# A change to a kernel

A Trainium2 kernel in raw Bass. Each change is traced through the code before it is run; then its result is given, and at the end why.

## The inputs

From the reference program:

~~~python
D_MODEL = 2048
BATCH = 1
SEQ = 256
DEPTH = 1
DEC_BATCH = 1
DEC_SEQ = 32
PAST_LEN = 128
CHUNK = 64
D_CONV = 1024
CONV_WIDTH = 31
N_HEADS = 16
N_KV_HEADS = 4
HEAD_DIM = 64
GROUP = N_HEADS // N_KV_HEADS
D_ATTN = N_HEADS * HEAD_DIM
KV_DIM = N_KV_HEADS * HEAD_DIM
D_MIX = D_CONV + D_ATTN
IN_COLS = 2 * D_CONV + D_ATTN + 2 * KV_DIM
ROT_DIM = HEAD_DIM // 4
ROPE_THETA = 500000.0
WINDOW = 128
WINDOW_CHUNKS = WINDOW // CHUNK
N_MEM = 256
MEM_HEADS = 4
MEM_HEAD_DIM = 128
D_MEM = MEM_HEADS * MEM_HEAD_DIM
PEER_HEADS = 8
N_KEYS = 128
N_EXPERTS = N_KEYS * N_KEYS
PEER_DK = 256
PEER_TOPK = 16
PEER_BLOCK = 256
EPS = 1e-6
NEG = -1e30
kernel_name = "hymba_conformer_swa_peer_stream_step"
~~~

The reference program's inputs, by name, type and shape:

~~~text
x_prompt: float32 [1, 256, 2048]
x_sample: float32 [1, 32, 2048]
mem_prompt: float32 [1, 256, 2048]
cache_conv: float32 [1, 1, 30, 1024]
cache_swa_k: float32 [1, 1, 128, 4, 64]
cache_swa_v: float32 [1, 1, 128, 4, 64]
cache_mem_k: float32 [1, 1, 256, 4, 128]
cache_mem_v: float32 [1, 1, 256, 4, 128]
norm_mix_g: float32 [1, 2048]
w_in: float32 [1, 2048, 3584]
conv_dw_w: float32 [1, 31, 1024]
conv_dw_b: float32 [1, 1024]
conv_ln_g: float32 [1, 1024]
conv_ln_b: float32 [1, 1024]
swa_sinks: float32 [1, 16]
w_out: float32 [1, 2048, 2048]
norm_cross_g: float32 [1, 2048]
norm_mem_g: float32 [1, 2048]
w_cq: float32 [1, 2048, 512]
w_ck: float32 [1, 2048, 512]
w_cv: float32 [1, 2048, 512]
w_co: float32 [1, 512, 2048]
norm_ffn_g: float32 [1, 2048]
peer_wq: float32 [1, 2048, 2048]
peer_subkeys: float32 [1, 8, 2, 128, 128]
peer_u: float32 [1, 16384, 2048]
peer_v: float32 [1, 16384, 2048]
norm_final_g: float32 [2048]
~~~

## The kernel

This version passes the check below. Parts that the changes do not touch are left out, as marked.

~~~python
from contextlib import ExitStack, contextmanager
import concourse.bass as bass
import numpy as np
from concourse import mybir
F32 = mybir.dt.float32
F32R = mybir.dt.float32r
U32 = mybir.dt.uint32
ALU = mybir.AluOpType
ACT = mybir.ActivationFunctionType
AX = mybir.AxisListType
ds = bass.ds
P = 128
D = 2048
DT = D // P
NP_, NS = 256, 32
N = NP_ + NS
MEM = 256
CONV = 1024
CT = CONV // P
# ... lines 20 to 24 left out
HD = 64
# ... lines 26 to 29 left out
K16 = 16
# ... lines 31 to 37 left out
RAW = 4
# ... lines 39 to 49 left out
XROW_IT, HST_IT, TURN_S = 29, 30, 1
XROW_EVAC, HST_EVAC = 4 * XROW_IT + TURN_S + 1, 4 * HST_IT + TURN_S + 1
NA = 32
NU = NP_ - NA
UNITS, HEADS = 18, 8
GROUP = P // NA
GROUPS = HEADS // GROUP
PICKS_A = GROUPS * K16
SAMPLE_UNIT, SAMPLE_PAIR = 16, 8
PAIR_ORDER = (0, 1, 4, 2, 5, 3, 6, 7, 8)
PICKS = 32
DC = D // 512
PQ_PARTS = {3: (0, 0), 4: (0, 1), 5: (1, 0), 6: (1, 1), 8: (2, 0), 9: (2, 1), 10: (3, 0), 11: (3, 1), 14: (8, 0)}
# ... lines 63 to 88 stand in the diff
BLK = 8
NBLK = 128 // BLK
C_ID, C_ONE, C_IOTA, C_ROT, C_COS, C_SIN, C_TOK = 0, 128, 256, 384, 512, 800, 1088
C_W = 1091
Q_GMIX, Q_GCROSS, Q_GMEM, Q_GFFN, Q_GFIN, Q_CW, Q_CB, Q_LG, Q_LB, Q_SINK = 0, 16, 32, 48, 64, 80, 328, 336, 344, 352
Q_W = 364
class Own:
    def __init__(self, eng, sem):
        self.eng, self.sem, self.n, self.it = eng, sem, 0, 0
    def done(self, ins, by=1):
        ins.then_inc(self.sem, by)
        self.n += by
    def wait(self, back=0):
        self.eng.wait_ge(self.sem, self.it + self.n - back)
    @contextmanager
    def loop(self, i, start, end, per):
# ... lines 105 to 108 left out
        self.n, self.it = n0 + per * (end - start), 0
# ... lines 110 to 124 left out
def cross_units():
    units = []
    for t in range(3):
        for hp in range(2):
            units.append(dict(t=t, hp=hp, rows=P if t < 2 else NS, subs=2, nk=MEM, pieces=[(0, P, 0), (P, P, 1)]))
    return units
def build(nc, dr):
    swa, cross = swa_units(), cross_units()
    ctx = ExitStack()
    with ctx:
        def sb(where, name, shape, dt=F32):
            return where.enter_context(nc.sbuf_tensor(name, shape, dt))
        def sem(name):
            return ctx.enter_context(nc.semaphore(name))
        cst = sb(ctx, "cst", [P, C_W])
        par = sb(ctx, "par", [P, Q_W])
        negsink = sb(ctx, "negsink", [P, 12])
        eps = sb(ctx, "eps", [P, 1])
        hT = sb(ctx, "hT", [P, DT, N])
        with ExitStack() as o:
# ... lines 145 to 152 stand in the diff
        with ExitStack() as o:
            memsq, memT = sb(o, "memsq", [P, DT, MEM]), sb(o, "memT", [P, DT, MEM])
        wh = sb(ctx, "wh", [P, RAW, DT, P], F32R)
        root = sb(ctx, "root", [P, N])
        rstd = sb(ctx, "rstd", [P, 2, N])
        with ExitStack() as o:
            xs = sb(o, "xs", [P, DT, NS])
        sqsum = sb(ctx, "sqsum", [P, N])
        sqt = sb(ctx, "sqt", [P, N])
        eidx = sb(ctx, "eidx", [P, PICKS], U32)
        gsp, hs, asp = sb(ctx, "gsp", [P, PICKS]), sb(ctx, "hs", [P, 2, PICKS]), sb(ctx, "asp", [P, PICKS])
        e = ExitStack()
        with e:
            mkvT = sb(e, "mkvT", [P, 8, MEM])
            mvtok = sb(e, "mvtok", [P, 2, MH * P])
            with ExitStack() as o:
# ... lines 169 to 186 left out
            with ExitStack() as o:
                sb(o, "over_B", [P, 2 * DT * N])
                with ExitStack() as o1:
                    xg = sb(o1, "xg", [P, DT, N])
                with ExitStack() as o1:
# ... lines 192 to 194 left out
                    with ExitStack() as o2:
# ... lines 196 to 198 left out
                    with ExitStack() as o2:
                        qcT = sb(o2, "qcT", [P, MH, N])
        u = ExitStack()
        with u:
            with ExitStack() as o:
                ring = sb(o, "ring", [P, 2, D])
                xrow = sb(o, "xrow", [P, D])
            stok = sb(u, "stok", [P, UNITS, 2, NKEYS])
            with ExitStack() as o:
                qp = sb(o, "qp", [P, 2, N])
# ... lines 209 to 214 stand in the diff
            tv = sb(u, "tv", [P, UNITS, K16])
            gij = sb(u, "gij", [P, 3, UNITS, K16])
            den = sb(u, "den", [P, 2])
            cell, cellf = sb(u, "cell", [P, 2, HEADS, K16], U32), sb(u, "cellf", [P, 2, K16])
            expert, gsum = sb(u, "expert", [P, 2, HEADS, K16]), sb(u, "gsum", [P, 2, HEADS, K16])
            same = sb(u, "same", [P, 2, HEADS, K16])
            own_rows, packed = sb(u, "own_rows", [P, 2, HEADS, K16], U32), sb(u, "packed", [P, 2, GROUPS, K16], U32)
            hs_a = sb(u, "hs_a", [P, 2, PICKS_A])
            blk = sb(u, "blk", [P, 2, K16], U32)
            sb(u, "over_block", [P, 1296 - 3 * 256 - 256 - 2 * PICKS_A - 2 * PICKS_A])
            hbg = sb(u, "hbg", [P, 8, NU])
            sb(u, "over_ah", [P, 8 * NA])
            v12 = sb(u, "v12", [P, 2, K16])
            i12 = sb(u, "i12", [P, 2, K16], U32)
            i12f = sb(u, "i12f", [P, 2, K16])
            cand = sb(u, "cand", [P, K16, K16])
# ... lines 231 to 236 stand in the diff
            sb(u, "over_al0", [P, 960])
            hsum = sb(u, "hsum", [P, 2, 2, NU])
            with ExitStack() as o:
                ring_a1 = sb(o, "ring_a1", [P, D])
            with ExitStack() as o:
# ... lines 242 to 248 stand in the diff
            hin, hin_a = sb(v, "hin", [P, BLK, NU]), sb(v, "hin_a", [P, BLK, NA])
            gin = sb(v, "gin", [P, BLK, NP_])
            ah = sb(v, "ah", [P, 2, BLK, NP_], F32R)
            sb(v, "over_hbg", [P, 64])
            al = sb(v, "al", [P, 2, BLK, NP_], F32R)
        acc = ctx.enter_context(nc.psum_tensor("acc", [P, 4, 512], F32))
        mis = ctx.enter_context(nc.psum_tensor("mis", [P, 4, 512], F32))
# ... lines 256 to 258 left out
        sinks = par[:, Q_SINK:Q_SINK + 12]
        banks = [[tile[:, c, :] for c in range(DC)] for tile in (acc, mis)]
        spare = hT[:].rearrange("p a n -> p (a n)")
        part3, sres = spare[0:NS, 0:D], spare[0:NS, D:2 * D]
        ssq, sroot, srstd, stmp = sqt[:, 0:16], sqt[:, 16:20], sqt[:, 20:24], sqt[:, 24:28]
        def bcast(ap, n, axis):
            return ap.unsqueeze(axis).broadcast_to(list(ap.shape[:axis]) + [n] + list(ap.shape[axis:]))
# ... lines 266 to 273 left out
        split_hi, split_lo = sem("split_hi"), sem("split_lo")
# ... lines 275 to 285 left out
        def att_sems(tag):
            names = ("score", "negmax", "prob", "norm", "turned", "turnout", "value", "valhi", "vallo")
            return {n: sem(f"{tag}_{n}") for n in names}
# ... lines 289 to 292 left out
        eidx_ready, xs_ready, xrow_turned, xrow_out = sem("eidx_ready"), sem("xs_ready"), sem("xrow_turned"), sem("xrow_out")
        pick_in = [sem("pick_in0"), sem("pick_in1")]
        dot_done, sgelu_done, sact_ready, vsum_done = sem("dot_done"), sem("sgelu_done"), sem("sact_ready"), sem("vsum_done")
        hst_turned, hst_copied, hst_out, hst_in = sem("hst_turned"), sem("hst_copied"), sem("hst_out"), sem("hst_in")
        res_turned, part_in, part_sum = sem("res_turned"), sem("part_in"), sem("part_sum")
        routed, exp_done = sem("routed"), sem("exp_done")
# ... lines 299 to 305 stand in the diff
        hg_in, prod_done, ah_done, act_ready = sem("hg_in"), sem("prod_done"), sem("ah_done"), sem("act_ready")
        pv_done, fin_in = sem("pv_done"), sem("fin_in")
        fin_sq, fin_sum, fin_root, y_ready, ys_ready = sem("fin_sq"), sem("fin_sum"), sem("fin_root"), sem("y_ready"), sem("ys_ready")
# ... lines 309 to 314 left out
        def swa_scores(k, un):
            lo, t0, g = un["lo"], un["t0"], un["g"]
            rows = slice(lo, lo + HD)
            if un["kind"] == "prompt":
                k0, nk = un["keys"]
                return [(mis[:, k % 2, 256 * j:256 * j + nk],
                         qch[rows, un["q0"] // CHUNK, t0 + 2 * j:t0 + 2 * j + 2, :].rearrange("p t q -> p (t q)"),
# ... lines 322 to 329 left out
        def swa_result(un):
            rows, t = slice(un["lo"], un["lo"] + HD), 8 + un["t0"]
# ... lines 332 to 351 left out
        def _(sp):
            sp.dma_start(par[:], dr["par"]).then_inc(par_in, 16)
# ... lines 354 to 373 left out
            for b in range(NBLK):
# ... lines 375 to 378 left out
                sp.dma_start(dr["G"][b].rearrange("p j n -> p (j n)").rearrange("p (a c) -> p a c", a=4), bcast(zero[:], 4, 1)).then_inc(zero_out, 16)
            sp.dma_start(dr["ha"].rearrange("p j n -> p (j n)").rearrange("p (a c) -> p a c", a=8), bcast(zero[:], 8, 1)).then_inc(zero_out, 16)
# ... lines 381 to 392 left out
            for n in range(120, 128):
                sp.wait_ge(slot_used, U0 + n - RAW + 1)
                sp.dma_start(raw[:, n % 4], dr["u"][n]).then_inc(raw_in[n % 4], 16)
                if n == 121:
                    sp.wait_ge(h_out, 32)
                    sp.wait_ge(routed, 1)
                    sp.wait_ge(h_a_out, 16 * PICKS_A)
# ... lines 400 to 438 left out
        def _(act):
# ... lines 440 to 443 left out
            def split(dst, src, gain):
                act.activation(dst, src, ACT.Copy, scale=gain).then_inc(split_hi, 1)
            def one(ap):
                return ap.rearrange("p a n -> p (a n)")
# ... lines 448 to 494 left out
            def attention(A, hooks):
                S, units, n = A["sems"], A["units"], len(A["units"])
                for k in range(n + 4):
# ... lines 498 to 509 left out
                    if 0 <= k - 4 < n:
                        act.wait_ge(S["value"], k - 3)
                        dh, _, src = A["result"](units[k - 4])
# ... lines 513 to 531 left out
            def ln_rootf():
                act.wait_ge(ln_var, 1)
                act.activation(root[:], acc[:, 1, 0:N], ACT.Sqrt, bias=eps[:, 0:1], scale=1.0 / CONV).then_inc(ln_root, 1)
            def conv_silu(t0, t1):
                act.wait_ge(ln_scaled, 1)
                for t in range(t0, t1):
                    act.activation(y[:, t, :], y[:, t, :], ACT.Silu, bias=par[:, Q_LB + t:Q_LB + t + 1],
                                   scale=par[:, Q_LG + t:Q_LG + t + 1]).then_inc(silu_done, 1)
            def conv_hi(t0, t1):
                for t in range(t0, t1):
                    act.wait_ge(silu_done, t + 1)
                    act.activation(xh[:, t, :], y[:, t, :], ACT.Copy).then_inc(split_hi, 1)
# ... lines 544 to 549 left out
            act.wait_ge(split_lo, DT + CT)
# ... lines 551 to 587 left out
            def normal_hi():
                for j in range(DT):
                    if j % 4 == 0:
                        act.wait_ge(xn_ready, j // 4 + 1)
                        if j < 12:
# ... lines 593 to 599 stand in the diff
                rows = slice(NS * (h % 4), NS * (h % 4) + NS)
                act.activation(stok[:, h:2 * HEADS:HEADS, s % 2, :], mis[:, s % 2, 0:2 * P].rearrange("p (t c) -> p t c", t=2), ACT.Copy)
                act.activation(stok[rows, SAMPLE_UNIT + h // 4, s % 2, :], mis[rows, s % 2, 2 * P:3 * P], ACT.Copy).then_inc(pq_out, 1)
            def softmax_exp(pair):
                act.wait_ge(top_ready, PAIR_ORDER.index(pair) + 1)
                act.activation(gij[:, 0, 2 * pair:2 * pair + 2, :], gij[:, 0, 2 * pair:2 * pair + 2, :], ACT.Exp).then_inc(exp_done, 1)
            def pack_rows(pair):
                act.wait_ge(own_ready, pair + 1)
                for h in (2 * pair, 2 * pair + 1):
                    q, a = h % GROUP, h // GROUP
                    act.dma_start(packed[NA * q:NA * q + NA, :, a, :], own_rows[P - NA:P, :, h, :]).then_inc(packed_in, 16)
# ... lines 611 to 628 left out
            def half_evac(q):
# ... lines 630 to 633 left out
                act.activation(hsum[:, q % 2], acc[:, c:c + 2, NU:2 * NU], ACT.Copy).then_inc(half_out, 1)
            act.sem_inc(gelu_done, 1)
            def row_evac(to, c, count):
                if c == 0:
                    act.wait_ge(xrow_turned, count)
                act.activation(to[:, 512 * c:512 * c + 512], mis[:, c, :], ACT.Copy).then_inc(xrow_out, 1)
            def hst_evac(s):
                if s == 0:
                    act.wait_ge(hst_turned, 1)
                act.activation(hst[0:NS, 512 * s:512 * s + 512], mis[0:NS, s, :], ACT.Copy).then_inc(hst_copied, 1)
            def four_times(count):
                act.wait_ge(xs_ready, count)
                act.activation(xs4[:], bcast(xs[:], P // NS, 2), ACT.Copy).then_inc(xs4_ready, 1)
            def gelu_a(c):
                at = slice(A_CHUNK * c, A_CHUNK * c + A_CHUNK)
                act.wait_ge(dot_a_done, A_CHUNK * c + A_CHUNK)
                act.activation(hs_a[:, 1, at], hs_a[:, 0, at], ACT.Gelu).then_inc(gelu_a_done, 1)
            def u_hook(n):
# ... lines 652 to 657 left out
                if n in PACK:
                    pack_rows(PACK[n])
                if n == 1:
                    four_times(1)
                if n == 4 * XROW_IT - 1:
# ... lines 663 to 673 stand in the diff
                    act_hi(0, 0)
            u_iteration(0, gelu=False, hook=u_hook)
            def act_hi(b, r):
# ... lines 677 to 701 left out
            def final_root(n, rows):
                act.activation(sroot[0:rows, n:n + 1], ssq[0:rows, 12 + n:13 + n], ACT.Sqrt, bias=eps[0:rows, 0:1],
                               scale=1.0 / D).then_inc(fin_root, 1)
# ... lines 705 to 715 left out
        def _(dve):
            own = Own(dve, dve_own)
            def lo_next(base, i, s, stride=4):
                n = s + AHEAD
                dve.wait_ge(hi_done, slot_no(base, i, s, stride) + AHEAD + 1)
                dve.tensor_tensor(wl[:, n % 4], raw[:, n % 4], wh[:, n % 4].bitcast(F32), ALU.subtract).then_inc(lo_done, 1)
            def slot_ready(base, i, s, stride=4):
                dve.wait_ge(slot_used, slot_no(base, i, s, stride) + 1)
            def split(dst, src, gain, hi, count):
                dve.wait_ge(split_hi, count)
                dve.scalar_tensor_tensor(dst, src, gain, hi.bitcast(F32), ALU.mult, ALU.subtract).then_inc(split_lo, 1)
            def one(ap):
                return ap.rearrange("p a n -> p (a n)")
            def norm_recip(n, src, cols=N):
# ... lines 730 to 732 left out
                own.wait(0)
                own.done(dve.tensor_scalar(t, src[:, 0:cols], 1.0 / D, EPS, ALU.mult, ALU.add))
                for _ in range(2):
                    own.wait(0)
                    own.done(dve.tensor_tensor(t, t, r, ALU.mult))
                own.wait(0)
                own.done(dve.tensor_scalar(t, t, -0.5, 1.5, ALU.mult, ALU.add))
                own.wait(0)
# ... lines 741 to 746 left out
            for t in range(DT):
                if t == 4:
                    dve.wait_ge(hi_done, 1)
                    dve.tensor_tensor(wl[:, 0], raw[:, 0], wh[:, 0].bitcast(F32), ALU.subtract).then_inc(lo_done, 1)
                split(xl[:, t, :], hT[:, t, :], par[:, Q_GMIX + t:Q_GMIX + t + 1], xh[:, t, :], t + 1)
            dve.wait_ge(hi_done, 2)
            dve.tensor_tensor(wl[:, 1], raw[:, 1], wh[:, 1].bitcast(F32), ALU.subtract).then_inc(lo_done, 1)
            def conv(ct, first, n0, n1):
                for n in range(n0, n1):
                    a = n % 2
                    if n == 31:
                        own.wait(0)
                        dve.tensor_tensor(one(y[:, ds(ct, 1), 0:NP_]), cacc[:, 0, 0:NP_], cacc[:, 1, 0:NP_], ALU.add)
                        dve.tensor_tensor(one(y[:, ds(ct, 1), NP_:N]), cacc[:, 0, S0:YW], cacc[:, 1, S0:YW], ALU.add).then_inc(conv_dve, 1)
# ... lines 761 to 763 left out
                    if n >= 2:
                        own.wait(1)
# ... lines 766 to 773 left out
            def glu_iteration(i, with_conv, first=False, last=False):
                for s in range(4):
# ... lines 776 to 780 left out
                    if s % 2 == 0:
                        if not (first and s == 0):
                            dve.wait_ge(sig_done, 2 * i + s // 2)
                        dve.tensor_tensor(gsb[:, 0, :], acc[:, s, 0:N], rstd[:, 1, :], ALU.mult).then_inc(gate_done, 1)
                        dve.wait_ge(gate_done, 2 * i + s // 2 + 1)
                        dve.sem_inc(acc_free, 1)
                    else:
# ... lines 788 to 790 left out
                        dve.tensor_tensor(one(glu[:, ds(ct, 1), HIST + S0:XW]), acc[:, s, NP_:N], gsb[:, 2, NP_:N], ALU.mult).then_inc(acc_free, 1)
# ... lines 792 to 822 left out
            def rope(n):
# ... lines 824 to 833 left out
                own.wait(0)
# ... lines 835 to 839 left out
            def attention(A, hooks):
                S, units, n = A["sems"], A["units"], len(A["units"])
                for k in range(n + 4):
# ... lines 843 to 848 left out
                    if k < n:
# ... lines 850 to 857 left out
                        own.wait(0)
                        if A is SWA:
                            c = un["sink"]
                            own.done(dve.scalar_tensor_tensor(small[:, r, 2:2 + m], small[:, r, 0:m], -A["scale"], negsink[:, c:c + m], ALU.mult, ALU.min))
                            own.wait(0)
                            dve.tensor_tensor(small[:, r, 4:4 + m], small[:, r, 2:2 + m], sinks[:, c:c + m], ALU.add).then_inc(S["negmax"], 1)
                        else:
                            dve.tensor_scalar(small[0:R, r, 2:2 + m], small[0:R, r, 0:m], -A["scale"], None, ALU.mult).then_inc(S["negmax"], 1)
                    if 0 <= k - 1 < n:
# ... lines 867 to 870 left out
                        if A is SWA:
                            own.done(dve.tensor_tensor(tot, tot, small[0:R, r, 8:8 + m], ALU.add))
                            own.wait(0)
                        own.done(dve.reciprocal(small[0:R, r, 10:10 + m], tot))
                        own.wait(0)
# ... lines 876 to 879 left out
            def ln_center():
                dve.wait_ge(ln_stat, 1)
                dve.tensor_scalar(sqt[:], acc[:, 0, 0:N], 1.0 / CONV, None, ALU.mult).then_inc(ln_mean, 1)
                dve.wait_ge(ln_mean, 1)
                dve.tensor_tensor(y[:], y[:], bcast(sqt[:], CT, 1), ALU.subtract).then_inc(ln_mean, 1)
            def ln_scale():
                dve.wait_ge(ln_root, 1)
                own.done(dve.reciprocal(sqsum[:], root[:]))
                own.wait(0)
                dve.wait_ge(ln_sq, 4)
                dve.tensor_tensor(y[:], y[:], bcast(sqsum[:], CT, 1), ALU.mult).then_inc(ln_scaled, 1)
            def conv_lo(t0, t1):
                for t in range(t0, t1):
                    dve.wait_ge(split_hi, DT + t + 1)
                    dve.tensor_tensor(xl[:, t, :], y[:, t, :], xh[:, t, :].bitcast(F32), ALU.subtract).then_inc(split_lo, 1)
# ... lines 895 to 905 left out
            def mem_evac(m):
                slot_ready(MEM0, 0, m)
                dve.tensor_tensor(mkvT[:, m, :], acc[:, 2 + m % 2, 0:MEM], rstd[:, 0, 0:MEM], ALU.mult).then_inc(acc_free, 1)
# ... lines 909 to 913 left out
            with dve.Fori(0, 4) as i:
                for s in range(4):
# ... lines 916 to 918 left out
                    dve.tensor_tensor(t, t, acc[:, s, 0:N], ALU.add).then_inc(acc_free, 1)
# ... lines 920 to 922 left out
            for s in range(4):
# ... lines 924 to 927 left out
                dve.tensor_tensor(qcT[:, s, :], acc[:, s, 0:N], rstd[:, 0, :], ALU.mult).then_inc(acc_free, 1)
            attention(CROSS, {})
            for s in range(4):
                lo_next(CO0, 0, s)
                for m in range(4 * s, 4 * s + 4):
# ... lines 933 to 936 left out
                    dve.tensor_tensor(hT[:, m, :], hT[:, m, :], acc[:, m % 4, 0:N], ALU.add).then_inc(co_free, 1)
                    dve.wait_ge(co_free, m + 1)
                    split(xl[:, m, :], hT[:, m, :], par[:, Q_GFFN + m:Q_GFFN + m + 1], xh[:, m, :], 2 * DT + CT + m + 1)
                dve.wait_ge(co_free, 4 * s + 4)
                dve.sem_inc(acc_free, 1)
            def pq(i, first):
                for s in range(4):
# ... lines 944 to 949 left out
                    if not (first and s < 2):
                        dve.wait_ge(pq_score, 4 * i + s - 1)
                    dve.tensor_tensor(qp[:, s % 2, :], acc[:, s, 0:N], rstd[:, 1, :], ALU.mult).then_inc(acc_free, 1)
# ... lines 953 to 959 stand in the diff
                dve.nop(nofuse=True)
            def route(un, part):
# ... lines 962 to 998 left out
            def u_evac(q):
# ... lines 1000 to 1004 left out
                dve.tensor_tensor(hbg[:, c:c + 2, :], acc[:, c:c + 2, 0:NU], hsum[:, q % 2], ALU.add).then_inc(acc_free, 2)
            def softmax_top(pair):
                two = slice(2 * pair, 2 * pair + 2)
                own.wait(0)
                dve.tensor_tensor(gij[:, 0, two, :], tv[:, two, :], bcast(tv[:, two, 0], K16, 2), ALU.subtract).then_inc(top_ready, 1)
            def softmax_gates(pair):
                gates = gij[:, 0, 2 * pair:2 * pair + 2, :]
                dve.wait_ge(exp_done, PAIR_ORDER.index(pair) + 1)
                own.done(dve.tensor_reduce(den[:], gates, AX.X, ALU.add))
                own.wait(0)
                own.done(dve.reciprocal(den[:], den[:]))
                own.wait(0)
                own.done(dve.tensor_tensor(gates, gates, bcast(den[:], K16, 2), ALU.mult))
            def sample_picks():
                dve.scalar_tensor_tensor(eidx[:].rearrange("p (a r) -> p a r", a=2), gij[:, 1, SAMPLE_UNIT:UNITS, :], float(NKEYS),
                                         gij[:, 2, SAMPLE_UNIT:UNITS, :], ALU.mult, ALU.add).then_inc(eidx_ready, 1)
                own.wait(0)
                own.done(dve.tensor_copy(gsp[:].rearrange("p (a r) -> p a r", a=2), gij[:, 0, SAMPLE_UNIT:UNITS, :]))
            def head_cells(pair):
# ... lines 1024 to 1028 left out
                own.wait(1)
                own.done(dve.tensor_scalar(blk[:], blk[:], 3, None, ALU.logical_shift_right))
                own.wait(1)
                own.done(dve.scalar_tensor_tensor(cellf[:], j_, float(NP_), cellf[:], ALU.mult, ALU.add))
                own.wait(0)
                dve.scalar_tensor_tensor(cell[:, t, h:h + 2], blk[:], float((P - 1) * BLK * NP_), cellf[:], ALU.mult, ALU.add).then_inc(cells_ready, 1)
                if t == 1:
                    own.done(dve.tensor_copy(own_rows[:, 0, h:h + 2], expert[:, t, h:h + 2]))
                    own.wait(0)
                    dve.tensor_scalar(own_rows[:, 1, h:h + 2], expert[:, t, h:h + 2], float(NA), cst[:, C_TOK + 2:C_TOK + 3],
                                      ALU.mult, ALU.add).then_inc(own_ready, 1)
            def gate_sum(m):
                (t, h), r = SUM_UNITS[m // K16], m % K16
                if r == 0:
                    own.wait(0)
                if m >= 2:
                    dve.wait_ge(sums_ready, m - 1)
# ... lines 1046 to 1051 stand in the diff
                dve.wait_ge(xrow_turned, 1)
                own.done(dve.tensor_tensor(xs[:], hT[:, :, NP_:N], bcast(par[:, Q_GFFN:Q_GFFN + DT], NS, 2), ALU.mult))
                own.wait(0)
                dve.tensor_tensor(xs[:], xs[:], bcast(rstd[:, 1, NP_:N], DT, 1), ALU.mult).then_inc(xs_ready, 1)
# ... lines 1056 to 1063 stand in the diff
                    dve.wait_ge(xrow_out, 8)
                dve.wait_ge(pick_in[g % 2], 16 * (g // 2 + 1))
                dve.tensor_tensor_reduce(ring[:, g % 2, :], ring[:, g % 2, :], xrow[:], 1.0, 0.0, ALU.mult, ALU.add,
# ... lines 1067 to 1070 left out
                    sample_picks()
                else:
                    head_cells(pair)
# ... lines 1074 to 1082 stand in the diff
                    if part == 0:
                        dve.wait_ge(pq_out, 2 * (un % HEADS) + 2)
                    route(un, part)
# ... lines 1086 to 1089 left out
                sums(PQ_SUMS.get(m, 0))
            def u_extras(n):
# ... lines 1092 to 1095 left out
                if n in PARTS:
                    route(*PARTS[n])
                if n in TOP:
                    softmax_top(TOP[n])
                    if TOP[n] == SAMPLE_PAIR:
                        own.wait(0)
# ... lines 1102 to 1116 left out
            def product(b):
                dve.wait_ge(hg_in, 80 * (b + 1))
                dve.tensor_tensor(gin[:, :, 0:NU], hin[:], gin[:, :, 0:NU], ALU.mult)
                dve.tensor_tensor(gin[:, :, NU:NP_], hin_a[:], gin[:, :, NU:NP_], ALU.mult).then_inc(prod_done, 1)
# ... lines 1121 to 1125 left out
            def pick_add(g):
                dve.wait_ge(pick_in[g % 2], 16 * ((PICKS + g) // 2 + 1))
                if g == 0:
# ... lines 1129 to 1131 left out
                    dve.tensor_scalar(xrow[:], ring[:, 0, :], asp[:, 0:1], None, ALU.mult).then_inc(vsum_done, 1)
                    return
                dve.wait_ge(vsum_done, g)
                dve.scalar_tensor_tensor(xrow[:], ring[:, g % 2, :], asp[:, g:g + 1], xrow[:], ALU.mult, ALU.add).then_inc(vsum_done, 1)
            def sample_sum(n):
# ... lines 1137 to 1143 left out
                if n < 4:
                    other = (sres, ring[0:NS, 0, :], ring[0:NS, 1, :], part3)[n]
                    dve.tensor_tensor(xrow[0:NS, :], xrow[0:NS, :], other, ALU.add).then_inc(part_sum, 1)
# ... lines 1147 to 1149 left out
            def final_rstd(n, rows):
# ... lines 1151 to 1154 left out
                for _ in range(2):
                    own.wait(0)
                    own.done(dve.tensor_tensor(t, t, r, ALU.mult))
                own.wait(0)
                own.done(dve.tensor_scalar(t, t, -0.5, 1.5, ALU.mult, ALU.add))
                own.wait(0)
                own.done(dve.tensor_tensor(r, r, t, ALU.mult))
                own.wait(0)
# ... lines 1163 to 1191 left out
            dve.scalar_tensor_tensor(xrow[0:NS, :], xrow[0:NS, :], srstd[0:NS, 2:3], gfb[0:NS, :], ALU.mult, ALU.mult).then_inc(ys_ready, 1)
            for n, t in enumerate((1, 0)):
                dve.wait_ge(fin_sq, DC * n + DC)
                dve.tensor_reduce(ssq[:, 12 + t:13 + t], ssq[:, DC * t:DC * t + DC], AX.X, ALU.add).then_inc(fin_sum, 1)
# ... lines 1196 to 1201 left out
        def _(pe):
            def product(out, w, mh, ml, n, before=None, freed=None):
                wr, blocks = w
                for j in range(n):
# ... lines 1206 to 1209 left out
                    pe.matmul(out, wh[:, wr, b, :], ml(j), start=False, stop=False)
                    ins = pe.matmul(out, wl[:, wr, b, :], mh(j), start=False, stop=(j == n - 1))
# ... lines 1212 to 1214 left out
            def slot(base, i, s, mh, ml, cols=N, before=None, stride=4, freed=None):
# ... lines 1216 to 1218 left out
                product(acc[:, s % 4, 0:cols], (s % 4, lambda j: j), lambda j: mh[:, j, 0:cols], lambda j: ml[:, j, 0:cols],
                        DT, before, freed).then_inc(slot_used, 1)
            def u_slot(i, s, first=False):
                g = slot_no(U0, i, s)
                pe.wait_ge(lo_done, g + 1)
                pe.wait_ge(acc_free, g + 1)
# ... lines 1225 to 1232 stand in the diff
                    n = n0 + c
                    pe.wait_ge(sq_done, n + 1)
                    for j in range(2):
                        ins = pe.matmul(mis[:, bank, 0:cols], ones, sqb[:, n % 2, j, 0:cols], start=(c == 0 and j == 0), stop=(c == 7 and j == 1))
                    ins.then_inc(sq_used, 1)
            slot(GLU0, 0, 0, xh, xl, before=lambda j: pe.wait_ge(split_lo, j + 1))
            pe.wait_ge(const_in, 16)
            squares(0, 2, N)
            for s in range(1, 4):
                slot(GLU0, 0, s, xh, xl)
            with pe.Fori(1, 4) as i:
                for s in range(4):
                    slot(GLU0, i, s, xh, xl)
# ... lines 1246 to 1318 left out
            def ln_sum():
                pe.wait_ge(rstd_done, 2)
                pe.wait_ge(ln_added, 1)
                pe.matmul(acc[:, 0, 0:N], ones, sqsum[:], start=True, stop=True).then_inc(ln_stat, 1)
# ... lines 1323 to 1344 left out
            pe.wait_ge(split_lo, DT + CT)
# ... lines 1346 to 1389 left out
            def scores(i, s, first):
# ... lines 1391 to 1397 left out
                rows = slice(NS * (h % 4), NS * (h % 4) + NS)
# ... lines 1399 to 1437 left out
            def v_iteration(i, first=False, last=False):
                for s in range(16):
# ... lines 1440 to 1445 left out
                    end = last and s == 15
# ... lines 1447 to 1457 left out
                    ins.then_inc(pv_done if end else slot_used, 1)
# ... lines 1459 to 1465 left out
        def _(pool):
            own = Own(pool, pool_own)
            def one(ap):
                return ap.rearrange("p a n -> p (a n)")
# ... lines 1470 to 1492 left out
            for t in range(1, CT - 1):
                pool.wait_ge(conv_dve, t + 1)
                if t > 1:
                    own.wait(0)
# ... lines 1497 to 1501 left out
            pool.wait_ge(conv_dve, CT)
            own.wait(0)
            pool.tensor_tensor(sqsum[:], sqsum[:], y[:, CT - 1, :], ALU.add).then_inc(ln_added, 1)
# ... lines 1505 to 1510 left out
            for c in range(1, 4):
                pool.wait_ge(ln_sq, c + 1)
                if c == 1:
                    own.done(pool.tensor_tensor(sqacc[:], sqb[:, 0], sqb[:, 1], ALU.add))
                    own.wait(0)
                    pool.sem_inc(ln_used, 2)
                else:
                    own.wait(0)
                    own.done(pool.tensor_tensor(sqacc[:], sqacc[:], sqb[:, c % 2], ALU.add))
            own.wait(0)
# ... lines 1521 to 1528 left out
            with pool.Fori(0, 4) as i, own.loop(i, 0, 4, 8):
                for s in range(4):
                    t = one(hT[:, ds(4 * i + s, 1), :])
                    pool.wait_ge(acc_free, slot_no(OUT0, i, s) + 5)
                    own.wait(0)
                    own.done(pool.tensor_tensor(sqt[:], t, t, ALU.mult))
                    own.wait(0)
                    own.done(pool.tensor_tensor(sqsum[:], sqsum[:], sqt[:], ALU.add))
            own.wait(0)
# ... lines 1538 to 1542 left out
            for m in range(DT):
                pool.wait_ge(co_free, m + 1)
                own.wait(0)
                own.done(pool.tensor_tensor(sqt[:], hT[:, m, :], hT[:, m, :], ALU.mult))
                own.wait(0)
                own.done(pool.tensor_tensor(sqsum[:], sqsum[:], sqt[:], ALU.add))
            own.wait(0)
# ... lines 1550 to 1552 left out
            for a in range(4):
                pool.tensor_tensor(xn[:, 4 * a:4 * a + 4, :], hT[:, 4 * a:4 * a + 4, 0:NP_], bcast(rstd[:, 1, 0:NP_], 4, 1), ALU.mult).then_inc(xn_ready, 1)
            def pick(g):
# ... lines 1556 to 1560 left out
                pool.indirect_dma_start(ring[:, g % 2, :], None, dr["ur" if g < PICKS else "vr"],
                                        bass.IndirectOffsetOnAxis(ap=eidx[:, k:k + 1], axis=0)).then_inc(pick_in[g % 2], 16)
            def own_pick(g):
                a, r = g // K16, g % K16
                if g == 0:
                    pool.wait_ge(pq_score, 16)
# ... lines 1567 to 1576 stand in the diff
                for g in range(A_CHUNK * c, A_CHUNK * c + A_CHUNK):
                    a, r = g // K16, g % K16
                    pool.indirect_dma_start(own_cells, bass.IndirectOffsetOnAxis(ap=packed[:, 1, a, r:r + 1], axis=0), hs_a[:, 1, g:g + 1],
                                            None).then_inc(h_a_out, 16)
            cells_of = dr["G"].rearrange("b p j n -> (b p j n)").unsqueeze(1)
            def write_cells(t, h):
                pair = 4 * (1 - t) + h // 2
                pool.wait_ge(cells_ready, PAIR_ORDER.index(pair) + 1)
# ... lines 1585 to 1592 stand in the diff
                            pool.wait_ge(sums_ready, K16 * SUM_UNITS.index((t, h)) + r + 4)
                        pool.indirect_dma_start(cells_of, to, gsum[:, t, h, r:r + 1], None).then_inc(scattered[t], 16)
                    else:
                        pool.indirect_dma_start(cells_of, to, gij[:, 0, 2 * pair + h % 2, r:r + 1], None).then_inc(scattered[t], 16)
            pool.wait_ge(zero_out, 16 * (NBLK + 1))
            for t, h in WRITES:
# ... lines 1599 to 1608 stand in the diff
            pool.wait_ge(routed, 1)
            pick(0)
            pick(1)
# ... lines 1612 to 1618 left out
            for q, to in ((1, ring[0:NS, 0, :]), (2, ring[0:NS, 1, :]), (3, part3)):
                pool.dma_start(to, xrow[NS * q:NS * q + NS, :]).then_inc(part_in, 16)
            pool.wait_ge(ys_ready, 1)
            pool.dma_start(dr["ys"], xrow[0:NS, :]).then_inc(ys_out, 16)
# ... lines 1623 to 1652 left out
def kernel(x_prompt, x_sample, mem_prompt, cache_conv, cache_swa_k, cache_swa_v, cache_mem_k, cache_mem_v,
# ... lines 1654 to 1675 left out
    par = np.concatenate(
# ... lines 1677 to 1696 left out
    dr = {n: nc.dram_tensor("in_" + n, x.shape, F32, kind="ExternalInput").ap() for n, x in host.items()}
    for n, shape in outs.items():
        dr[n] = nc.dram_tensor("out_" + n, shape, F32, kind="ExternalOutput").ap()
# ... lines 1700 to 1706 left out
    def rows(t):
# ... lines 1708 to 1716 left out
~~~

## The check

Each version is built for the chip and then run in the instruction-level simulator with its race detector on. The run must end, and the outputs must be finite and agree with the reference within bounds. A version can fail by a data race, a semaphore race, a deadlock, NaN or inf, wrong values, a read of memory that it has not written, or a refusal by the build. The simulator fills memory that was never written with NaN and refuses most reads of bytes that still belong to an earlier tile.

## Change 1, to the kernel above

~~~diff
--- before.py
+++ after.py
@@ -63,26 +63,27 @@
 PQ_TOP, PQ_EXP, PQ_GATES = {6: 0, 11: 1}, {7: 0, 12: 1}, {7: 0, 12: 1}
 PQ_PACK = {9: 0, 14: 1}
 PQ_SUMS = {12: 8, 13: 8}
-PARTS = {4: (8, 1), 8: (9, 0), 12: (9, 1), 16: (4, 0), 20: (4, 1), 24: (5, 0), 28: (5, 1), 31: (10, 0), 35: (10, 1), 38: (11, 0),
-         42: (11, 1), 45: (6, 0), 49: (6, 1), 52: (7, 0), 56: (7, 1), 60: (12, 0), 64: (12, 1), 68: (13, 0), 73: (13, 1),
-         77: (14, 0), 81: (14, 1), 85: (15, 0), 90: (15, 1), 95: (16, 0), 99: (16, 1), 103: (17, 0), 107: (17, 1)}
-TOP = {12: 4, 28: 2, 42: 5, 56: 3, 73: 6, 90: 7, 107: 8}
+PARTS = {4: (8, 1), 5: (9, 0), 7: (9, 1), 12: (4, 0), 15: (4, 1), 17: (5, 0), 20: (5, 1), 29: (10, 0), 32: (10, 1), 35: (11, 0),
+         37: (11, 1), 44: (6, 0), 47: (6, 1), 49: (7, 0), 52: (7, 1), 63: (12, 0), 65: (12, 1), 68: (13, 0), 71: (13, 1),
+         79: (14, 0), 81: (14, 1), 84: (15, 0), 87: (15, 1), 101: (16, 0), 105: (16, 1), 109: (17, 0), 113: (17, 1)}
+TOP = {7: 4, 20: 2, 37: 5, 52: 3, 71: 6, 87: 7, 113: 8}
 EXP = {n + 1: p for n, p in TOP.items()}
 GATES = {n + 2: p for n, p in TOP.items()}
-PACK = {32: 2, 60: 3}
+PACK = {24: 2, 56: 3}
 SUM_UNITS = ((1, 1), (1, 2), (1, 3), (0, 1), (1, 4), (1, 5), (0, 2), (0, 3), (1, 6), (1, 7), (0, 4), (0, 5), (0, 6), (0, 7))
-SUMS = {1: 6, 2: 6, 3: 4, 5: 6, 6: 5, 7: 5, 15: 5, 17: 5, 19: 6, 31: 4, 32: 4, 33: 4, 36: 4, 37: 4, 39: 4, 40: 4, 41: 4,
-        46: 4, 47: 4, 48: 4, 51: 4, 53: 4, 54: 4, 55: 4, 57: 4, 59: 5, 61: 5, 62: 6, 63: 5, 65: 5, 66: 6,
-        76: 4, 78: 4, 79: 4, 80: 4, 82: 4, 84: 4, 86: 4, 88: 4, 93: 8, 94: 8, 96: 8, 98: 8}
+SUMS = {0: 16, 1: 16, 11: 16, 23: 8, 24: 4, 25: 8, 27: 8, 28: 4, 41: 16, 43: 16, 55: 4, 56: 8, 57: 4, 59: 8, 60: 4, 61: 4,
+        73: 8, 74: 4, 75: 8, 76: 4, 77: 8, 89: 4, 91: 8, 93: 4, 95: 8, 97: 4, 99: 4}
+WIDE_SUMS = 3
 DOT_SLOTS = list(range(10, 71, 4)) + [78, 82, 86, 90] + list(range(92, 116, 2))
 A_DOTS = {n: g for g, n in enumerate(DOT_SLOTS)}
 A_GELUS = {24: 0, 40: 1, 56: 2, 72: 3, 92: 4, 100: 5, 108: 6, 116: 7}
 A_CHUNK = 4
 WRITES = ((1, 0), (1, 1), (1, 2), (1, 3), (0, 0), (0, 1), (1, 4), (1, 5), (0, 2), (0, 3), (1, 6), (1, 7), (0, 4), (0, 5), (0, 6), (0, 7))
-A_PICKS = {(1, 2): {2: 0, 4: 1}, (1, 3): {8: 2}, (0, 0): {8: 3}, (0, 1): {0: 4, 12: 5}, (1, 4): {0: 6, 4: 7}, (1, 5): {0: 8, 6: 9},
-           (0, 2): {0: 10, 6: 11}, (0, 3): {0: 12, 6: 13}, (1, 6): {0: 14, 6: 15}, (1, 7): {0: 16, 8: 17}, (0, 4): {2: 18, 10: 19},
-           (0, 5): {4: 20}, (0, 6): {0: 21, 4: 22, 9: 23, 13: 24}, (0, 7): {0: 25, 3: 26, 8: 27, 13: 28}}
-A_CELLS = {(0, 1): 0, (1, 5): 1, (0, 3): 2, (1, 7): 3, (0, 5): 4}
+A_PICKS = {(1, 2): {0: (0, 1, 2)}, (1, 3): {13: (3,)}, (0, 0): {9: (4,)}, (0, 1): {4: (5,)}, (1, 4): {0: (6,), 11: (7,)},
+           (1, 5): {3: (8,), 15: (9,)}, (0, 2): {0: (10,), 5: (11,)}, (0, 3): {0: (12,), 9: (13,)}, (1, 6): {0: (14,), 11: (15,)},
+           (1, 7): {3: (16,), 15: (17,)}, (0, 4): {0: (18,)}, (0, 5): {0: (19,), 10: (20,)},
+           (0, 6): {0: (21,), 4: (22,), 9: (23,), 14: (24,)}, (0, 7): {0: (25,), 5: (26,), 11: (27,)}}
+A_CELLS = {(1, 4): 0, (0, 2): 1, (1, 6): 2, (0, 4): 3, (0, 6): 4, (0, 7): 5}
 V_DOTS = {2 * n: n for n in range(PICKS)}
 V_GELU = 2 * PICKS
 V_ADDS = {V_GELU + 1 + 13 * n // 8: n for n in range(PICKS)}
@@ -145,8 +146,10 @@
             gfb = sb(o, "gfb", [P, D])
             sb(o, "over_xh", [P, DT * N - D])
             yout = sb(o, "yout", [P, 2, D])
-        xhl = sb(ctx, "xhl", [P, 2, DT, N], F32R)
-        xh, xl = xhl[:, 0], xhl[:, 1]
+        xhl = sb(ctx, "xhl", [P, DT, 2, N], F32R)
+        xh, xl = xhl[:, :, 0], xhl[:, :, 1]
+        xu = xhl[:].rearrange("p d a n -> p d (a n)")
+        xuh, xul = xu[:, :, 0:NU], xu[:, :, NU:2 * NU]
         with ExitStack() as o:
             raw = sb(o, "raw", [P, RAW, DT, P])
         wl = sb(ctx, "wl", [P, RAW, DT, P], F32R)
@@ -209,6 +212,9 @@
                 sb(o, "over_operand_C", [P, 2304])
                 skT = sb(o, "skT", [P, 16, NKEYS])
             with ExitStack() as o:
+                sb(o, "over_qp", [P, 2 * N])
+                ring_a2 = sb(o, "ring_a2", [P, D])
+            with ExitStack() as o:
                 ring_a0 = sb(o, "ring_a0", [P, D])
                 xrow_a = sb(o, "xrow_a", [P, D])
             sb(u, "over_skT", [P, 4928])
@@ -231,6 +237,8 @@
             tsel = sb(u, "tsel", [P, K16], U32)
             tab = sb(u, "tab", [P, 2, K16], U32)
             eqb = sb(u, "eqb", [P, 2, K16, K16])
+            with ExitStack() as o:
+                seq = sb(o, "seq", [P, K16 * K16 * (WIDE_SUMS + 1)])
             sb(u, "over_sun", [P, 272])
             with ExitStack() as o:
                 xn = sb(o, "xn", [P, DT, NP_])
@@ -242,7 +250,7 @@
                 xs4 = sb(o, "xs4", [P, DT, P // NS, NS])
             with ExitStack() as o:
                 hst = sb(o, "hst", [P, D])
-        ring_a = (ring_a0, ring_a1)
+        ring_a = (ring_a0, ring_a1, ring_a2)
         v = ExitStack()
         with v:
             sb(v, "over_ring", [P, 3 * D])
@@ -299,7 +307,7 @@
         zeroed, zero_out, cells_ready = sem("zeroed"), sem("zero_out"), sem("cells_ready")
         xn_ready, xn_free, sums_ready = sem("xn_ready"), sem("xn_free"), sem("sums_ready")
         xs4_ready, own_ready, packed_in = sem("xs4_ready"), sem("own_ready"), sem("packed_in")
-        pick_a_in = [sem("pick_a_in0"), sem("pick_a_in1")]
+        pick_a_in = [sem("pick_a_in0"), sem("pick_a_in1"), sem("pick_a_in2")]
         dot_a_done, gelu_a_done, h_a_out = sem("dot_a_done"), sem("gelu_a_done"), sem("h_a_out")
         scattered = [sem("scattered0"), sem("scattered1")]
         half_out, gelu_done, h_out = sem("half_out"), sem("gelu_done"), sem("h_out")
@@ -593,7 +601,7 @@
                             act.wait_ge(xn_free, j // 4 + 1)
                         else:
                             act.wait_ge(slot_used, U0)
-                    split(xh[:, j, 0:NU], xn[:, j, 0:NU], par[:, Q_GFFN + j:Q_GFFN + j + 1])
+                    split(xuh[:, j, :], xn[:, j, 0:NU], par[:, Q_GFFN + j:Q_GFFN + j + 1])
             def pq_scores(i, s):
                 act.wait_ge(pq_score, 4 * i + s + 1)
                 h = 2 * i + s // 2
@@ -663,11 +671,12 @@
                     four_times(2)
                 if 3 <= n < 7:
                     row_evac(xrow_a, n - 3, 1)
-                if XROW_EVAC <= n < XROW_EVAC + 4:
-                    row_evac(xrow, n - XROW_EVAC, 2)
-                if HST_EVAC <= n < HST_EVAC + 4:
-                    hst_evac(n - HST_EVAC)
-                if n == HST_EVAC + 4:
+                for c in (0, 1):
+                    if XROW_EVAC <= n < XROW_EVAC + 2:
+                        row_evac(xrow, 2 * (n - XROW_EVAC) + c, 2)
+                    if HST_EVAC <= n < HST_EVAC + 2:
+                        hst_evac(2 * (n - HST_EVAC) + c)
+                if n == HST_EVAC + 2:
                     act.wait_ge(hst_copied, 4)
                     act.dma_start(dr["hst"], hst[0:NS, :]).then_inc(hst_out, 16)
                 if n == 4 * 31 + 2:
@@ -953,7 +962,7 @@
                     first_heads(4 * i + s)
             def normal_lo():
                 for j in range(DT):
-                    split(xl[:, j, 0:NU], xn[:, j, 0:NU], par[:, Q_GFFN + j:Q_GFFN + j + 1], xh[:, j, 0:NU], 3 * DT + CT + j + 1)
+                    split(xul[:, j, :], xn[:, j, 0:NU], par[:, Q_GFFN + j:Q_GFFN + j + 1], xuh[:, j, :], 3 * DT + CT + j + 1)
             iota16 = iota[:, 0:K16]
             def waited(back):
                 own.wait(back)
@@ -1046,6 +1055,21 @@
                 u = HEADS * (1 - t)
                 dve.scalar_tensor_tensor(same[:, m % 2, 0:h + 1, :], expert[:, t, 0:h + 1, :], expert[:, t, h, r:r + 1], gij[:, 0, u:u + h + 1, :],
                                          ALU.is_equal, ALU.mult, accum_out=gsum[:, t, h, r:r + 1]).then_inc(sums_ready, 1)
+            def wide_sum(m):
+                t, h = SUM_UNITS[m // K16]
+                u, width = HEADS * (1 - t), K16 * (h + 1)
+                eq = seq[:, 0:K16 * width].rearrange("p (r x) -> p r x", r=K16)
+                experts, gates = one(expert[:, t, 0:h + 1, :]), one(gij[:, 0, u:u + h + 1, :])
+                if m == K16:
+                    dve.wait_ge(split_lo, 4 * DT + CT)
+                    dve.wait_ge(xs_ready, 1)
+                own.wait(0)
+                dve.wait_ge(sums_ready, m)
+                own.done(dve.tensor_tensor(eq, bcast(experts, K16, 1), bcast(expert[:, t, h, :], width, 2), ALU.is_equal))
+                own.wait(0)
+                own.done(dve.tensor_tensor(eq, eq, bcast(gates, K16, 1), ALU.mult))
+                own.wait(0)
+                dve.tensor_reduce(gsum[:, t, h, :], eq, AX.X, ALU.add).then_inc(sums_ready, K16)
             def own_x():
                 dve.tensor_tensor(xs[:], xn[:, :, NU:NP_], bcast(par[:, Q_GFFN:Q_GFFN + DT], NA, 2), ALU.mult).then_inc(xs_ready, 1)
             def sample_rows():
@@ -1056,8 +1080,8 @@
             def own_dot(g):
                 if g == 0:
                     dve.wait_ge(xrow_out, 4)
-                dve.wait_ge(pick_a_in[g % 2], 16 * (g // 2 + 1))
-                rows = ring_a[g % 2]
+                dve.wait_ge(pick_a_in[g % 3], 16 * (g // 3 + 1))
+                rows = ring_a[g % 3]
                 dve.tensor_tensor_reduce(rows[:], rows[:], xrow_a[:], 1.0, 0.0, ALU.mult, ALU.add, hs_a[:, 0, g:g + 1]).then_inc(dot_a_done, 1)
             def pick_dot(g):
                 if g == 0:
@@ -1074,9 +1098,14 @@
             summed = 0
             def sums(count):
                 nonlocal summed
-                for _ in range(count):
-                    gate_sum(summed)
-                    summed += 1
+                end = summed + count
+                while summed < end:
+                    if summed >= K16 and SUM_UNITS[summed // K16][1] <= WIDE_SUMS:
+                        wide_sum(summed)
+                        summed += K16
+                    else:
+                        gate_sum(summed)
+                        summed += 1
             def first_heads(m):
                 if m in PQ_PARTS:
                     un, part = PQ_PARTS[m]
@@ -1225,8 +1254,8 @@
                 for j in range(DT):
                     if first:
                         pe.wait_ge(split_lo, 3 * DT + CT + j + 1)
-                    pe.matmul(acc[:, s, 0:2 * NU].rearrange("p (a n) -> p a n", a=2), wh[:, s, j, :], xhl[:, :, j, 0:NU], start=(j == 0), stop=False)
-                    ins = pe.matmul(acc[:, s, 0:NU], wl[:, s, j, :], xh[:, j, 0:NU], start=False, stop=(j == DT - 1))
+                    pe.matmul(acc[:, s, 0:2 * NU], wh[:, s, j, :], xu[:, j, 0:2 * NU], start=(j == 0), stop=False)
+                    ins = pe.matmul(acc[:, s, 0:NU], wl[:, s, j, :], xuh[:, j, :], start=False, stop=(j == DT - 1))
                 ins.then_inc(slot_used, 1)
             def squares(n0, bank, cols):
                 for c in range(8):
@@ -1567,10 +1596,10 @@
                     pool.wait_ge(xrow_turned, 1)
                 if r == 0:
                     pool.wait_ge(packed_in, 16 * GROUP * (a + 1))
-                if g >= 2:
-                    pool.wait_ge(dot_a_done, g - 1)
-                pool.indirect_dma_start(ring_a[g % 2][:], None, dr["ur"],
-                                        bass.IndirectOffsetOnAxis(ap=packed[:, 0, a, r:r + 1], axis=0)).then_inc(pick_a_in[g % 2], 16)
+                if g >= 3:
+                    pool.wait_ge(dot_a_done, g - 2)
+                pool.indirect_dma_start(ring_a[g % 3][:], None, dr["ur"],
+                                        bass.IndirectOffsetOnAxis(ap=packed[:, 0, a, r:r + 1], axis=0)).then_inc(pick_a_in[g % 3], 16)
             own_cells = dr["ha"].rearrange("p j n -> (p j n)").unsqueeze(1)
             def own_hidden(c):
                 pool.wait_ge(gelu_a_done, c + 1)
@@ -1585,8 +1614,8 @@
                 if h:
                     pool.wait_ge(scattered[t], 16 * K16 * h)
                 for r in range(K16):
-                    if r in A_PICKS.get((t, h), {}):
-                        own_pick(A_PICKS[t, h][r])
+                    for g in A_PICKS.get((t, h), {}).get(r, ()):
+                        own_pick(g)
                     to = bass.IndirectOffsetOnAxis(ap=cell[:, t, h, r:r + 1], axis=0)
                     if (t, h) in SUM_UNITS:
                         if r % 4 == 0:
@@ -1599,10 +1628,10 @@
                 write_cells(t, h)
                 if (t, h) in A_CELLS:
                     own_hidden(A_CELLS[t, h])
+            own_pick(28)
             own_pick(29)
-            own_hidden(5)
+            own_hidden(6)
             own_pick(30)
-            own_hidden(6)
             own_pick(31)
             own_hidden(7)
             pool.wait_ge(eidx_ready, 1)
~~~

### Trace

1. The diff, hunk by hunk.
   - Schedules: `PARTS`, `TOP`, `PACK`, `SUMS`, `A_PICKS` (values become tuples), `A_CELLS`, new `WIDE_SUMS = 3`.
   - `xhl` becomes `[P, DT, 2, N]`; `xh`, `xl` become strided views; new `xu`, `xuh`, `xul`.
   - New overlay `over_qp` + `ring_a2`, before `ring_a0` and `xrow_a`.
   - New overlay `seq`, before `over_sun`.
   - `ring_a` has three members; `pick_a_in` has three semaphores.
   - `normal_hi`, `normal_lo` use `xuh`, `xul`.
   - `row_evac(xrow)` and `hst_evac` go two per slot.
   - New `wide_sum`; `sums` chooses between it and `gate_sum`.
   - `own_dot`, `own_pick` go modulo 3.
   - `u_slot` reads `xu[:, j, 0:2 * NU]`.
   - `write_cells` loops over tuples; the tail order of `own_pick` and `own_hidden` changes.

2. Sum counts. `SUM_UNITS` has 14 entries, so 224 sums. `PQ_SUMS` gives 16. The new `SUMS` gives 48 by n=11, 80 by n=28, 112 by n=43, 144 by n=61, 176 by n=77 and 208 by n=99. 16 + 208 = 224. Does a wide step ever start inside a count smaller than 16? Wide units are indices 1, 2, 3 (n=0, 1, 11) and 6, 7 (n=41, 43), each with count 16. Indices 4 and 5 take 8+4+8+8+4 = 32 by `gate_sum`. The counts close exactly.

3. Operand layout. NU = 256 - 32 = 224 and N = 288. A row of `xu` holds 576 words: `xuh` is 0:224, `xul` is 224:448. So `xul[j]` covers `xh[j, 224:288]` and `xl[j, 0:160]`. Can `normal_lo` overwrite sample columns of `xh` that the last query product still reads? `normal_hi` waits on `xn_free` for j < 12 and on `slot_used, U0` for the rest, and `normal_lo` waits on `split_hi` at `3 * DT + CT + j + 1`, so it follows. The `xn_free` increment is left out. If it follows the last matmul of its group of four j, as the wait's count suggests, both views are covered.
   The matmul's moving operand is 448 contiguous words and its output 448 fp32 in one bank, within the 512 limit that the Trainium skill's PSUM page gives. `acc[:, s, 0:2 * NU]` has the same columns as the old two-block view. Legal.

4. `seq`: 256 × 4 = 1024 words, from the base at which `over_sun` (272) begins; `xn` begins 272 words above. So `seq` covers the first 752 words of `xn`. Does a wide sum destroy `xn` while it is live? At `m == K16` there are `dve.wait_ge(split_lo, 4 * DT + CT)`, after which both splits of `xn[:, :, 0:NU]` are done, and `dve.wait_ge(xs_ready, 1)`, after `own_x` has read the rest. The later sample `xs` comes from `hT`. Above `over_sun` stands `over_al0` (960), so `hsum` begins at 1232, beyond `seq`. This closes on the two waits.
   Widths: unit (1,3) gives 16 × 64 = 1024, exactly the size. `own.wait(0)` separates the three dependent vector instructions, and `then_inc(sums_ready, K16)` keeps the count that `write_cells` waits for.

5. Evacuations. `XROW_EVAC` = 4·29 + 2 = 118, so n = 118 and 119 evacuate four banks; `HST_EVAC` = 122, so 122 and 123, with the store at 124 behind `hst_copied, 4`. `row_evac` waits at c == 0 and `hst_evac` at s == 0, which come first. Closed.

6. Placement of the third ring slot. Offsets in words from the base of `u`, with NKEYS = 128 as the input constants have it: `stok` is 18·2·128 = 4608 words, 0 to 4608. The first overlay above it is `qp` (576) at 4608 to 5184, `over_operand_C` (2304) to 7488 and `skT` (2048) to 9536. It closes and its space returns to 4608. The permanent filler `over_skT` of 4928 words ends at 4608 + 4928 = 9536, the end of `skT`, which confirms that each overlay restarts at 4608.
   The new block is `over_qp` 4608 to 5184 and `ring_a2` 5184 to 7232. Its `with` ends at the added `with ExitStack() as o:`, which precedes `ring_a0`. So `ring_a0` starts again at 4608 and runs to 6656, and `xrow_a` from 6656 to 8704.
   Therefore `ring_a2` shares 5184 to 6656 (1472 words) with `ring_a0`, and 6656 to 7232 (576 words) with `xrow_a`. `ring_a1` lies above `hsum`, elsewhere.

7. Are `ring_a2` and `ring_a0` ever live together? `A_PICKS` has `(1, 2): {0: (0, 1, 2)}`, so picks 0, 1 and 2 are issued one after another. The added guard is `if g >= 3: pool.wait_ge(dot_a_done, g - 2)`. For g = 2 it does not run, and `r == 0` is false, so the `packed_in` wait does not run either.
   Pick 0 writes `ring_a0` and increments `pick_a_in[0]`; pick 2 writes `ring_a2` and increments `pick_a_in[2]`. Both write words 5184 to 6656 on all partitions with nothing between them. The Trainium skill's DMA page says that DMAs through the same engine or queue are not ordered against each other, and that only waiting on the completion semaphore orders them. No such wait stands there.

8. Could the consumer order them? `own_dot(0)` waits `pick_a_in[0]` at 16 and `xrow_out` at 4, then reads and writes `ring_a0`. It does not wait for `pick_a_in[2]`, and pick 2 does not wait for `dot_a_done`. So even if the two DMAs were taken as queue-ordered, the dot's access and pick 2's write stay unordered.
   A middle trip: pick 3 goes to `ring_a0` after `dot_a_done` ≥ 1, while `own_dot(2)` is still to read `ring_a2`; it needs only picks up to 2. Pick 3 therefore overwrites words 5184 to 6656 unordered with dot 2.

9. `xrow_a` too: the scalar engine writes its columns by `row_evac(xrow_a, n - 3, 1)` for n = 3 to 6, on `xrow_turned`. Pick 2 writes columns 0 to 576 of it and waits neither for `xrow_out` nor for the dots that read it. Every later dot reads `xrow_a[:]` whole, so picks 5, 8 and so on damage it as well. Another unordered pair.

10. Remaining order. Picks 0 to 27 are in `A_PICKS`, 28 to 31 in the tail; chunks 0 to 5 in `A_CELLS`, 6 and 7 in the tail. `own_hidden(6)` needs dots up to 27, which need picks up to 27, issued before it. `own_pick(31)` waits `dot_a_done` 29, which needs pick 28. No cycle appears in the printed part.

11. Weighing. The operand layout, `seq` and the counts close on the lines quoted. The placement does not: three slots that must be live together include two at overlapping addresses, and `xrow_a` is hit as well. Values would also come out wrong, but the unordered writes and reads arise on every schedule at the first three picks, and the detector is on. The forecast is a data race between picks 0 and 2, or between pick 2 and `own_dot(0)` or the evacuation of `xrow_a`.

Verdict before the run: it fails with a data race (chance of passing: 4 in 100).

### Result

The version failed with a data race.

~~~text
RaceCondition: Single-core race (core 0)
WRITE(ring_a2) without proper synchronization with prior op WRITE(xrow_a) which is Activation instruction #380, but this WRITE is only synchronized with Activation instructions through #376. The current op is SDMA packets on SWDGE queue 0 (qPoolDynamic) engines 0,1,2,3,4,5,6,7,8,9,10,11,12,13,14,15 (#47 on engine 0).
Prior Instruction I-1422 : ACT Activation wait:S[xrow_turned]>=1 out=[dt.float32@xrow_a_set:[[2048, 128], [1, 512]]] in=[dt.float32@mis_set:[[2048, 128], [1, 512]], 0, 1, 0] func=ActivationFunctionType.Copy  update:S[xrow_out]++1
Current Instruction I-11812 :  PL DMACopy out=[dt.float32@ring_a2_set:[[2048, 128], [1, 2048]]] in=[dt.float32@in_ur_set:[[2048, 16384], [1, 2048]], dt.uint32@packed_set+2:[[64, 128], [1, 1]], R[Pool_last_index_11810]] queue=qPoolDynamic mode=Copy oob_is_err=True cce_op=AluOpType.bypass single_packet=False ant_dge_precooked=False  update:S[pick_a_in2]+=16
~~~

## Trying a fix

Step 9, resting on step 6, found it: the message's I-11812, the SWDGE write of `ring_a2`, is ordered with Activation only through #376, while I-1422, #380, writes the overlapping `xrow_a` behind `xrow_turned`. Steps 7 and 8's overlap with `ring_a0` needs the same disjoint placement.

~~~diff
--- before.py
+++ after.py
@@ -147,4 +147,6 @@
             sb(o, "over_xh", [P, DT * N - D])
             yout = sb(o, "yout", [P, 2, D])
+        with ExitStack() as o:
+            xrow_a = sb(o, "xrow_a", [P, DT, 2 * N])[:, :, 2 * NU:2 * N]
         xhl = sb(ctx, "xhl", [P, DT, 2, N], F32R)
         xh, xl = xhl[:, :, 0], xhl[:, :, 1]
@@ -213,9 +215,6 @@
                 skT = sb(o, "skT", [P, 16, NKEYS])
             with ExitStack() as o:
-                sb(o, "over_qp", [P, 2 * N])
+                ring_a0 = sb(o, "ring_a0", [P, D])
                 ring_a2 = sb(o, "ring_a2", [P, D])
-            with ExitStack() as o:
-                ring_a0 = sb(o, "ring_a0", [P, D])
-                xrow_a = sb(o, "xrow_a", [P, D])
             sb(u, "over_skT", [P, 4928])
             tv = sb(u, "tv", [P, UNITS, K16])
@@ -645,5 +644,5 @@
                 if c == 0:
                     act.wait_ge(xrow_turned, count)
-                act.activation(to[:, 512 * c:512 * c + 512], mis[:, c, :], ACT.Copy).then_inc(xrow_out, 1)
+                act.activation(to[:, 4 * c:4 * c + 4, :], mis[:, c, :].rearrange("p (a n) -> p a n", a=4), ACT.Copy).then_inc(xrow_out, 1)
             def hst_evac(s):
                 if s == 0:
@@ -674,5 +673,5 @@
                 for c in (0, 1):
                     if XROW_EVAC <= n < XROW_EVAC + 2:
-                        row_evac(xrow, 2 * (n - XROW_EVAC) + c, 2)
+                        row_evac(xrow[:].rearrange("p (a n) -> p a n", a=DT), 2 * (n - XROW_EVAC) + c, 2)
                     if HST_EVAC <= n < HST_EVAC + 2:
                         hst_evac(2 * (n - HST_EVAC) + c)
@@ -1082,6 +1081,6 @@
                     dve.wait_ge(xrow_out, 4)
                 dve.wait_ge(pick_a_in[g % 3], 16 * (g // 3 + 1))
-                rows = ring_a[g % 3]
-                dve.tensor_tensor_reduce(rows[:], rows[:], xrow_a[:], 1.0, 0.0, ALU.mult, ALU.add, hs_a[:, 0, g:g + 1]).then_inc(dot_a_done, 1)
+                rows = ring_a[g % 3][:].rearrange("p (a n) -> p a n", a=DT)
+                dve.tensor_tensor_reduce(rows, rows, xrow_a, 1.0, 0.0, ALU.mult, ALU.add, hs_a[:, 0, g:g + 1]).then_inc(dot_a_done, 1)
             def pick_dot(g):
                 if g == 0:
~~~

`ring_a0` and `ring_a2` become disjoint below `over_skT`. `xrow_a` takes words 448 to 576 of each of 16 operand rows, 2048 in all, which `u_slot` never reads; `xrow_turned` likely puts its writes after the query products. The space total is unchanged. Risks are the three-dimensional reduction, strided overlap tracking and a left-out load of `gfb` or user of `xrow_a`. The disjoint addresses outweigh these risks. Chance of passing: 77 in 100.

The patched version failed with a data race.

~~~text
RaceCondition: Single-core race (core 0)
WRITE(h_own) without proper synchronization with prior op WRITE(h_own) that updates h_a_out to 304, but this WRITE only waited on h_a_out >= 256. Both are SDMA packets (numbered per (queue, engine) ring, over the whole run, in the order their producers registered them): prior is packet #296 on SWDGE queue 0 (qPoolDynamic) engine 12; current is packet #318 on SWDGE queue 0 (qPoolDynamic) engine 4: different SDMA engines of one queue, and nothing but a waited semaphore orders packets across engines. Remedy: wait the earlier DMA's semaphore before issuing the later one, or keep every packet of on [cut]
[cut]
~~~

### A second try, on top of the first

The first fault is gone; another that it hid shows. Counting Pool's DMAs from the first message's #47, pick 2, makes #296 the `own_hidden` scatter of g = 18 and #318 that of g = 21, chunks 4 and 5. Heads of one token can choose one expert, hence one cell. The changed `A_CELLS` puts chunk 4 after (0, 6) and 5 after (0, 7). Entering (0, 7), `scattered[0]` covers only (0, 6), which follows g = 15: `h_a_out` 256, likely by ring order. Chunk 5's `gelu_a_done` reaches back to pick 23, also issued before chunk 4. Previously chunk 4 followed (0, 5). Each chunk needs the earlier chunks' completion; chunks 2 and 3 have the same gap. A wait in `own_hidden` serves all and keeps the schedule. The message's tail is cut.

~~~diff
--- before.py
+++ after.py
@@ -1602,4 +1602,6 @@
             own_cells = dr["ha"].rearrange("p j n -> (p j n)").unsqueeze(1)
             def own_hidden(c):
+                if c:
+                    pool.wait_ge(h_a_out, 16 * A_CHUNK * c)
                 pool.wait_ge(gelu_a_done, c + 1)
                 for g in range(A_CHUNK * c, A_CHUNK * c + A_CHUNK):
~~~

Before chunk c exactly 4c scatters have been issued, each adding 16, so `16 * A_CHUNK * c` counts them all and waits for nothing still to be issued: no deadlock follows. Chunk 5 is then ordered after g = 18. Scatters within a chunk stay unordered, but their membership is unchanged and the version before the change passed with it. The remaining risk is the later phase, where left-out loads meet the moved `xrow_a`. Chance of passing: 85 in 100.

The patched version passed the check.

The passing run confirms the disjoint placement and the chunk waits together, on the simulator's data and not on a chip. The placement alone ended the first race but met the second. The two patches together cure both faults, and the second gives up overlap between chunks. "covers only (0, 6)" is false: `scattered[0]` covers (0, 0) to (0, 6). "below `over_skT`" should read inside its words. Chunks 5 and 6 had the gap too, before the change as well: `own_hidden(6)` needs only picks up to 27, which both schedules issue before chunk 5. Within a chunk, scatters stay unordered. An equal cell means the same expert and token, so by the printed lines the two scatters appear to carry the same value: the second fault is a missing order rather than a wrong value shown. That the query products end before `xrow_a` is written, and that the load of `gfb` does not meet it, rest on left-out lines. "likely" marks the guesses.

## Why change 1 failed

The deciding rule, from the code and the Trainium skill's DMA page, is that where buffers share bytes the next write must be ordered after the last access, as by a wait on its completion. Before the change `ring_a` had no third buffer, and the wait on `scattered[0]` before (0, 7) covered (0, 6), which was issued after chunk 4, so it ordered chunk 5 after chunk 4.

The second fault has the same rule: scatters that name one cell must be ordered, here by a completion wait, since their packets can run on different engines.

On a chip the first fault harms too: whichever write lands last, later picks overwrite `xrow_a` while dots still read it (not run).

The trace in hindsight. The forecast was right. Steps 6 and 9 decided it: the placement arithmetic gives the 576 shared words, and step 9 names the pair in the message. Step 7's overlap of picks 0 and 2, and step 8's of pick 2 with dot 0, are sound in the printed code but were not reported by a run; the patched version has neither. Step 3 rested on the left-out `xn_free` increment. The patched version keeps the operand layout, `seq` and the paired evacuations and passes, which bears out steps 2 to 5 for the simulator only. Step 10 looked at the new places of `own_hidden` for a cycle only. Whether two chunks could scatter to one cell was not asked, and the second run showed that as a separate fault, which the first had hidden.

To carry over. When a ring gains a buffer by overlay, compute its word range against every block that restarts at the same base, its sibling slots and their other operand included. Then check that each write to shared bytes is ordered after the last use of the buffer it overlaps, or place the buffers apart. When a schedule moves scatters that may name the same cell, check also which completion wait still separates them.
